# A change to a kernel

A Trainium2 kernel in raw Bass. Each change is traced through the code before it is run; then its result is given, and at the end why.

## The inputs

From the reference program:

~~~python
D_MODEL = 1024
BATCH = 1
SEQ = 256
DEPTH = 2
POOL_WINDOWS = (2, 4, 8, 16)
POOL_GROUPS = len(POOL_WINDOWS)
POOL_GROUP_DIM = D_MODEL // POOL_GROUPS
POOL_WIDTH = POOL_GROUPS * POOL_GROUP_DIM
ATTN_GROUPS = ((128, 1), (512, 4), (2048, 16))
HEADS_PER_GROUP = 4
N_HEADS = HEADS_PER_GROUP * len(ATTN_GROUPS)
HEAD_DIM = D_MODEL // 8
ATTN_WIDTH = N_HEADS * HEAD_DIM
ATTN_OUT = HEADS_PER_GROUP * HEAD_DIM
Q_BLOCK = 64
NEG_INF = -1e30
N_BUCKETS = 32
MAX_DISTANCE = 1024
D_FF = ((8 * D_MODEL // 3 + 255) // 256) * 256
CONV_WIDTH = 3
EPS = 1e-6
SPLITS = [int(s) for s in np.cumsum([POOL_WIDTH, ATTN_WIDTH, ATTN_WIDTH, ATTN_WIDTH, D_MODEL])]
IN_WIDTH = POOL_WIDTH + 3 * ATTN_WIDTH + 2 * D_MODEL
N_EVEN = (DEPTH + 1) // 2
N_ODD = DEPTH // 2
HGRN_DIM = D_MODEL // 2
HGRN_HEAD_DIM = 128
HGRN_HEADS = HGRN_DIM // HGRN_HEAD_DIM
HGRN_CHUNK = 64
S5_DIM = D_MODEL - HGRN_DIM
S5_GROUP = 16
S5_GROUPS = S5_DIM // S5_GROUP
S5_STATE = 64
S5_DT_MIN = 1e-3
def setup_inputs(seed=0):
    out = dict(first_inputs(seed))
    for name, value in second_inputs(seed + 1).items():
        if name != "x":
            out[name + "_2"] = value
    return out
def setup_inputs(seed=0):
    import zlib
    import numpy as np
    out = dict(_drawn_inputs(seed))
    spreads = {}
    factors = {'pool_scale': 2.943,
     'conv_b': 5.437,
     'norm_mix_g_2': 2.71,
     'norm_ffn_g_2': 2.87,
     'final_norm_g_2': 8.29,
     'hgrn_norm_g_2': 6.321,
     's5_a_re_2': 64.0,
     's5_a_im_2': 32.088,
     's5_log_dt_2': 31.768,
     's5_b_re_2': 43.904,
     's5_b_im_2': 45.08,
     's5_c_re_2': 44.056,
     's5_c_im_2': 44.656,
     's5_b_glu_2': 8.0,
     'mla_q_norm_g_2': 8.0,
     'mla_kv_norm_g_2': 8.0,
     'ffn_conv_b_2': 4.167}
    for name, (base, spread) in spreads.items():
        noise = np.random.default_rng([zlib.crc32(name.encode()), seed]).standard_normal(out[name].shape)
        drawn = base * np.exp(spread * noise) if base else spread * noise
        out[name] = __import__('jax').numpy.asarray(drawn.astype(out[name].dtype))
    for name, factor in factors.items():
        out[name] = (out[name] * factor).astype(out[name].dtype)
    return out
~~~

## The kernel

This version passes the check below. Parts that the changes do not touch are left out, as marked.

~~~python
from contextlib import ExitStack
import concourse.bass as bass
from concourse import mybir
import numpy as np
F32 = mybir.dt.float32
F32R = mybir.dt.float32r
I32 = mybir.dt.int32
ACT = mybir.ActivationFunctionType
ALU = mybir.AluOpType
AX = mybir.AxisListType
P = 128
S = 256
ST = S // P
D = 1024
DC = D // P
DH = 128
SLOTS = 4
# ... lines 18 to 21 left out
BUCKETS, MAX_DISTANCE = 32, 1024
TAB = 2 * S - 1
FF = 2816
# ... lines 25 to 30 left out
RAW = 4
SPL = 3
BANK = 512
SG, SP_ = 32, 64
SC = SG * SP_ // P
# ... lines 36 to 38 left out
T5 = 4
# ... lines 40 to 46 left out
class Block:
    def __init__(self, kind, n, ncol, kc, tiles, banks, start=True, stop=True, halves=False, fixed=None):
        self.kind, self.n, self.ncol, self.kc, self.tiles, self.banks = kind, n, ncol, kc, tiles, banks
        self.halves, self.fixed = halves, fixed
        self.start, self.stop, self.used = start, stop, kc * ncol
def ftiles(cols, kc, x0=0):
    return [(t * S, "f", [(c, x0 + c) for c in range(kc)], t * P, P, 0) for t in range(cols // P)]
# ... lines 54 to 57 left out
def make_plan():
    plan = []
    def ffn(n):
        for j in range(PAIRS):
            plan.append(Block("up_a", n, 256, DC, htiles(256, DC), 2, halves=True))
            plan.append(Block("up_g", n, 256, DC, htiles(256, DC), 2, halves=True))
        for j in range(4):
            for k, (c0, kc) in enumerate(((0, 8), (8, 8), (16, 6))):
                plan.append(Block("down", n, 256, kc, htiles(256, kc, c0), 2, k == 0, k == 2, True))
    for layer in range(2):
        for kind in "vqkug":
# ... lines 69 to 77 left out
        plan += [Block("wb", layer, 512, 4, ftiles(512, 4), 2) for _ in range(2)]
# ... lines 79 to 91 stand in the diff
    uk = [Block("uk", 0, 512, 2, ftiles(512, 2), 2) for _ in range(2)]
# ... lines 93 to 96 left out
    out, last, bank = 0, [0] * 8, 0
# ... lines 98 to 103 left out
        bank = bank if b.fixed is None else b.fixed
        b.bank = bank
# ... lines 106 to 111 left out
PLAN = make_plan()
# ... lines 113 to 115 left out
def last(kind, n=0):
    return max(i for i, b in enumerate(PLAN) if b.kind == kind and b.n == n)
def first(kind, n=0):
    return next(i for i, b in enumerate(PLAN) if b.kind == kind and b.n == n)
def at(kind, j, n=0):
# ... lines 121 to 133 left out
CCOL, NCONST = {}, 0
# ... lines 135 to 137 left out
class Side:
    def __init__(self, eng, own):
        self.eng, self.own, self.given, self.taken, self.last = eng, own, {}, {}, None
    def give(self, ins, sem=None):
        sem = sem or self.own
        ins.then_inc(sem, 1)
        self.given[sem.name] = self.given.get(sem.name, 0) + 1
        self.last = (sem, self.given[sem.name])
        return ins
    def take(self, sem, events=1):
        self.taken[sem.name] = self.taken.get(sem.name, 0) + events
        self.eng.wait_ge(sem, self.taken[sem.name])
    def settle(self):
        self.eng.wait_ge(*self.last)
def two_blocks_kernel(nc, a):
    ctx = ExitStack()
    with ctx:
        base = [(nc.sbuf_base + 31) // 32 * 32]
        def region(size):
            at = base[0]
            base[0] += size
            return at
        def tile(name, at, shape, dt=F32):
            return nc.alloc_sbuf_tensor_at(name, shape, dt, offset=at)
        K = 1024
# ... lines 163 to 168 left out
        x_hi, x_lo = x_two[:, :, 0, :], x_two[:, :, 1, :]
        at_tmp = region(8 * K)
        tmp = tile("tmp", at_tmp, [P, DC, S])
        r_bm, r_hid, r_gate, r_att = region(24 * K), region(45568), region(16 * K), region(14 * K)
        par = tile("par", region(NPAR * 4 + 31 & ~31), [P, NPAR])
        cst = tile("cst", region(NCONST * 4 + 31 & ~31), [P, NCONST])
        ones = tile("ones", region(512), [P, P])
        small = tile("small", region(256), [P, 64])
        rstd = tile("rstd", region(2080), [P, 2 * S + 2])
        gg = tile("gg", region(32), [P, DC])
# ... lines 179 to 185 stand in the diff
        kt = tile("kt", r_hid + 12 * K, [P, HEADS, S])
# ... lines 187 to 203 left out
        xb_two = tile("xb_two", r_gate, [P, DC, 2, S], F32R)
# ... lines 205 to 214 stand in the diff
        es = tile("es", r_att + 4 * K, [P, SC, NK])
# ... lines 216 to 220 left out
        fe, key, qb, cum, dd, eb, enb, v2, sgate, smask = (
            tile(n, r_hid + 4 * K * j, [P, 4 * S]) for j, n in enumerate(names))
        up = tile("up", r_hid + 40 * K, [P, 4, T5, NK])
        am = tile("am", r_att + 8 * K, [P, 8, P])
        ket = tile("ket", r_bm + 4 * K, [P, 8, P])
# ... lines 226 to 243 left out
        tab = tile("tab", r_gate, [P, 2, SLOTS, TAB + 1])
# ... lines 245 to 250 stand in the diff
        G = ctx.enter_context(nc.psum_tensor("gemm", [P, 4 * BANK], F32))
        A = ctx.enter_context(nc.psum_tensor("aux", [P, 4 * BANK], F32))
        ident = cst[:, CCOL["ident"]:CCOL["ident"] + P]
# ... lines 254 to 260 left out
        mx, nm, sums, rs = small[:, 28:29], small[:, 29:30], small[:, 30:31], small[:, 31:32]
        m_mx, m_nm, m_sums, m_rs = ([small[:, 48 + 4 * n + 2 * k:50 + 4 * n + 2 * k] for k in range(2)] for n in range(4))
        def vec(name, c):
            return par[:, COL[name] + c:COL[name] + c + 1]
        def out_banks(b):
            at = (b.bank % 4) * BANK
            return (G if b.bank < 4 else A)[:, at:at + b.banks * BANK]
# ... lines 268 to 272 left out
        def sem(name):
            return ctx.enter_context(nc.semaphore(name))
        x_in, par_in, cst_in = sem("x_in"), sem("par_in"), sem("cst_in")
        s5_in, s5b_in, pos_in, hot_in, s5c_in = sem("s5_in"), sem("s5b_in"), sem("pos_in"), sem("hot_in"), sem("s5c_in")
        relb_in, bm_in = sem("relb_in"), sem("bm_in")
        tab_out = [sem(f"tab_out{j}") for j in range(GROUPS)]
        raw_in = [sem(f"raw_in{j}") for j in range(RAW)]
        out_done = sem("out_done")
        w_hi_ready, w_lo_ready = sem("w_hi_ready"), sem("w_lo_ready")
        mm_done = sem("mm_done")
        read_out = sem("read_out")
        act_own, dve_own, pool_own = sem("act_own"), sem("dve_own"), sem("pool_own")
        ones_ready = sem("ones_ready")
        x_f32, x_hi_ready, x_ready = sem("x_f32"), sem("x_hi_ready"), sem("x_ready")
        pair_squared, sums_ready = sem("pair_squared"), sem("sums_ready")
        sq_ready, ms_ready, rms_ready = sem("sq_ready"), sem("ms_ready"), sem("rms_ready")
# ... lines 289 to 298 left out
        conv_mid, conv_done, act_ready, act_scaled, y_hi, y_ready = (
# ... lines 300 to 307 stand in the diff
        rden_ready, lbd_ready, lbe_ready = sem("rden_ready"), sem("lbd_ready"), sem("lbe_ready")
        f_ready, ln_ready, cum_ready, eb_ready, qd_ready = (sem("f_ready"), sem("ln_ready"), sem("cum_ready"),
                                                            sem("eb_ready"), sem("qd_ready"))
        att_ready, am_ready, ket_psum, ket_ready = sem("att_ready"), sem("am_ready"), sem("ket_psum"), sem("ket_ready")
# ... lines 312 to 320 left out
        def _(sp):
            def load(dst, src, s):
                sp.dma_start(dst, src).then_inc(s, 16)
            load(h[:, :, :], a["x"].rearrange("(c p) s -> p c s", p=P), x_in)
            load(par[:, :], a["params"], par_in)
            def weights(i):
                b = PLAN[i]
                if i >= RAW:
                    sp.wait_ge(mm_done, i - RAW + 1)
# ... lines 330 to 339 left out
            def store_table(g):
                sp.wait_ge(tab_copied, g + 1)
                load(tab_dram[g * SLOTS:(g + 1) * SLOTS].rearrange("h p n -> p h n"), tab[:, g % 2, :, :], tab_out[g])
            def load_bias(s):
                if s == 0:
                    for s_ in tab_out:
                        sp.wait_ge(s_, 16)
                    sp.wait_ge(s5_kept, 1)
                for q in range(ST):
                    src = bass.AP(tab_dram.tensor, s * P * (TAB + 1) + S - 1 - q * P,
                                  [[TAB, P], [SLOTS * P * (TAB + 1), GROUPS], [1, S]])
                    load(bm[:, q, s, :].rearrange("p (g n) -> p g n", g=GROUPS), src, bm_in)
            for i in range(RAW, N):
                weights(i)
                if i in (8, 10, 12):
# ... lines 355 to 364 stand in the diff
                load(out[:, 2 * j:2 * j + 2, :], tmp[:, 2 * j:2 * j + 2, :], out_done)
            sp.wait_ge(out_done, 4 * 16)
# ... lines 367 to 373 stand in the diff
                pe.wait_ge(w_lo_ready, i + 1)
                if b.freed:
                    pe.wait_ge(read_out, b.freed)
                todo = dict(chunks_at)
                mm = None
# ... lines 379 to 381 left out
                for part in parts:
                    for at, (off, kind, pairs, c0, n, t) in enumerate(b.tiles):
                        o = (b.bank * BANK if b.banks else 0) + off
                        for k in part:
# ... lines 386 to 394 left out
                            else:
                                out = dst[:, o:o + n]
                                tok = slice(t * P, (t + 1) * P)
                                two = [(hi[:, xc, tok], wh[:, wc, c0:c0 + n]), (hi[:, xc, tok], wl[:, wc, c0:c0 + n]),
                                       (lo[:, xc, tok], wh[:, wc, c0:c0 + n])]
# ... lines 400 to 405 stand in the diff
                wh = w_hi[i % SPL][:, 0:b.used].rearrange("p (c n) -> p c n", c=b.kc)
                wl = w_lo[i % RAW][:, 0:b.used].rearrange("p (c n) -> p c n", c=b.kc)
                pe.wait_ge(w_lo_ready, i + 1)
                if b.freed:
                    pe.wait_ge(read_out, b.freed)
# ... lines 411 to 428 left out
            def mean_square(chunks, outs):
                me.take(sq_ready)
                mm = None
                for cs, o in zip(chunks, outs):
                    for k, c in enumerate(cs):
                        mm = pe.matmul(A[:, o:o + S], ones[:, :], tmp[:, c, :], start=k == 0, stop=k == len(cs) - 1,
                                       skip_group_check=True)
                me.give(mm, ms_ready)
# ... lines 437 to 453 left out
            def ffn(n, between=()):
# ... lines 455 to 461 left out
                for j in range(12):
                    wait = {0: {0: (y_ready, 4)}, 1: {8: (y_ready, 4)}, 2: {16: (y_ready, 3)}}.get(j, ())
# ... lines 464 to 500 left out
            def mixer(layer):
# ... lines 502 to 535 left out
                for j in range(4):
# ... lines 537 to 567 stand in the diff
            i = first("eu")
# ... lines 569 to 589 left out
            def s5_from_inputs():
                me.take(bu_read)
                for g in range(4):
                    for d in range(T5):
                        pe.matmul(A[:, g * S + d * NK:(g + 1) * S], s5_k[:, g, d, :, :], up[:, g, 0:T5 - d, :],
# ... lines 595 to 601 stand in the diff
                        o = g * S + c * NK
                        for part in range(2):
                            for q in range(4):
                                m = pe.matmul(A[32 * q:32 * q + 32, o + 1:o + NK], s5_cw[:, part, 4 * g + q, c, :],
                                              s5_t[2 * part][:, 4 * g + q, 0:NK - 1], start=False, stop=part == 1,
                                              skip_group_check=True, tile_position=(0, 32 * q))
# ... lines 608 to 622 left out
            def chunk_state(n):
                if n == 0:
                    me.take(ket_ready)
                    pe.wait_ge(read_out, PLAN[first("ei") + 1].out)
# ... lines 627 to 633 left out
            def chunk_outputs():
                me.take(st_ready, 2)
                m = None
                for c in range(4):
                    for t in range(ST):
# ... lines 639 to 641 left out
                        for n in range(2 * t, 2 * t + 2):
                            if n:
                                oo = o + (n % 2) * CH
# ... lines 645 to 655 stand in the diff
            gemm(i + 4, x_hi, x_lo)
            s5_from_inputs()
# ... lines 658 to 675 stand in the diff
                m = None
                for c in cs:
                    m = pe.matmul(A[:, o:o + S], ones[:, :], sqm[:, c, :], start=c == cs[0], stop=c == cs[-1],
                                  skip_group_check=True)
# ... lines 680 to 688 left out
            def turned_q(j):
                pe.wait_ge(read_out, PLAN[at("uq", j)].out)
# ... lines 691 to 699 left out
            pe.wait_ge(read_out, PLAN[first("mp") + 1].out)
# ... lines 701 to 785 left out
        def _(act):
# ... lines 787 to 795 left out
            def split_next(i):
                split(i + SPL)
# ... lines 798 to 800 left out
            def hi(dst, src, scale=1.0):
                me.take(x_f32)
                me.give(act.activation(dst, src, ACT.Copy, scale=scale), x_hi_ready)
            def root(outs):
                me.take(ms_ready)
                for k, (dst, off, width, count_) in enumerate(outs):
                    ins = act.activation(dst, A[:, off:off + width], ACT.Sqrt, bias=eps, scale=1.0 / count_)
                me.give(ins, rms_ready)
            def feed(j, g, xh=x_hi, x=h, sq=tmp):
                for c in (2 * j, 2 * j + 1):
                    ins = act.activation(xh[:, c, :], x[:, c, :], ACT.Copy, scale=g(c))
                me.give(ins, x_hi_ready)
                me.give(act.activation(sq[:, 2 * j:2 * j + 2, :], x[:, 2 * j:2 * j + 2, :], ACT.Square), pair_squared)
            def named(name):
                return lambda c: vec(name, c)
            def feed_after(i, g, xh=x_hi, step=1, then=lambda k: None):
                for j in range(4):
                    for k in range(step - 1):
                        split_next(i + step * j + k)
                        then(step * j + k)
                    act.wait_ge(read_out, PLAN[i + step * j + step - 1].out)
                    feed(j, g, xh)
                    split_next(i + step * j + step - 1)
                    then(step * j + step - 1)
# ... lines 825 to 868 left out
            def mixer(layer):
# ... lines 870 to 896 left out
                act.wait_ge(mm_done, ip + 1)
# ... lines 898 to 940 left out
# ... lines 941 to 952 stand in the diff
                    ins = act.activation(sq2[:, c, :], h[:, c, :], ACT.Square, scale=vec("norm_f", c))
                me.give(ins, sq_ready)
# ... lines 955 to 963 stand in the diff
# ... lines 964 to 976 left out
            def sigmoid_in(j):
                act.wait_ge(gate_in, 19 + j)
                me.give(act.activation(sgate[:, j * BANK:(j + 1) * BANK], fe[:, j * BANK:(j + 1) * BANK], ACT.Tanh,
                                       scale=0.5), gate_ready)
# ... lines 981 to 990 left out
# ... lines 991 to 1024 stand in the diff
            root([(rstd[:, 0:S], 0, S, D)])
            def latents(j, cs, name, c0):
                act.wait_ge(read_out, PLAN[i + j].out)
# ... lines 1028 to 1060 left out
            for j in range(4):
                act.wait_ge(read_out, PLAN[i + j].out)
# ... lines 1063 to 1065 left out
            def squares(i):
                for j in range(4):
                    split_all(i + 3 * j, 3)
                    act.wait_ge(read_out, PLAN[i + 3 * j + 2].out)
# ... lines 1070 to 1073 left out
        def _(v):
# ... lines 1075 to 1083 left out
            def split_next(i):
                split(i + SPL)
            def lo(dst, src, hi_, scale=1.0):
                me.take(x_hi_ready)
                me.give(v.scalar_tensor_tensor(out=dst, in0=src, scalar=scale, in1=hi_.bitcast(F32), op0=ALU.mult,
                                               op1=ALU.subtract), x_ready)
# ... lines 1090 to 1092 left out
            def feed(j, g, xh=x_hi, xl=x_lo, x=h):
                me.take(x_hi_ready)
                for c in (2 * j, 2 * j + 1):
                    ins = v.scalar_tensor_tensor(out=xl[:, c, :], in0=x[:, c, :], scalar=g(c), in1=xh[:, c, :].bitcast(F32),
                                                 op0=ALU.mult, op1=ALU.subtract)
                me.give(ins, x_ready)
            def named(name):
                return lambda c: vec(name, c)
            def add_feed(i, g, xh=x_hi, xl=x_lo, step=1, then=lambda k: None):
                for j in range(4):
                    for k in range(step - 1):
                        split_next(i + step * j + k)
                        then(step * j + k)
                    add_h(i + step * j + step - 1, j)
                    me.settle()
                    if g is not None:
                        feed(j, g, xh, xl)
                    split_next(i + step * j + step - 1)
            def root(width=S):
                me.take(rms_ready)
                me.give(v.reciprocal(rstd[:, 0:width], rstd[:, 0:width]), rstd_ready)
                me.settle()
            def by_token(dst, i, chunks=2, r=0):
                scale = rstd[:, r:r + S].rearrange("p (o s) -> p o s", o=1).to_broadcast([P, chunks, S])
                me.give(v.tensor_tensor(dst, scale, psum(i)[:, 0:chunks * S].rearrange("p (c s) -> p c s", c=chunks),
                                        ALU.mult), read_out)
# ... lines 1119 to 1339 left out
            mixer(0)
# ... lines 1341 to 1347 stand in the diff
                me.settle()
                for q in range(4):
                    rows = slice(32 * q, 32 * q + 32)
# ... lines 1351 to 1355 left out
            me.give(v.reciprocal(rf[:, :], rf[:, :]))
# ... lines 1357 to 1362 stand in the diff
            me.give(v.reciprocal(rstd[:, 0:S], rstd[:, 0:S]))
# ... lines 1364 to 1377 left out
            def values(j):
                p = psum(i + 6 + j)
                for t in range(ST):
                    ins = v.tensor_scalar(v24[:, t, j * S:(j + 1) * S], p[:, t * S:(t + 1) * S], rstd[:, S + t:S + t + 1],
# ... lines 1382 to 1388 stand in the diff
                me.take(gate_ready)
                g = sgate[:, j * BANK:(j + 1) * BANK]
                gated(g, g, fe[:, j * BANK:(j + 1) * BANK])
            def chunk_state(n):
# ... lines 1393 to 1425 left out
            def s5_rotate_back():
# ... lines 1427 to 1433 left out
                me.give(v.tensor_tensor(t3, t2, es_, ALU.mult))
# ... lines 1435 to 1441 stand in the diff
            split_next(i + 1)
# ... lines 1443 to 1457 left out
            me.settle()
# ... lines 1459 to 1464 stand in the diff
            values(0)
# ... lines 1466 to 1468 left out
            v.tensor_tensor(enb[:, :], enb[:, :], key[:, :], ALU.mult)
# ... lines 1470 to 1475 stand in the diff
            for r in (0, CH):
                ins = v.copy_predicated(am[r:r + CH, :, r:r + CH],
# ... lines 1478 to 1517 stand in the diff
            root()
# ... lines 1519 to 1640 left out
        def _(g):
# ... lines 1642 to 1645 left out
            def sum_squares(between=()):
                me.take(pair_squared)
                for j in range(1, 4):
                    if between:
                        between[j - 1]()
                    me.take(pair_squared)
                    tt(tmp[:, 0:2, :], tmp[:, 0:2, :], tmp[:, 2 * j:2 * j + 2, :], ALU.add, sums_ready if j == 3 else None)
# ... lines 1653 to 1689 left out
            def by_group(x):
                return x.rearrange("p (g q) n -> p g q n", q=4)
            def wide(x):
                return by_group(x.rearrange("p (t o) -> p t o", o=1).to_broadcast([P, SC, 32]))
            def half(out, a, x, b, y, op, extra, signal=None):
# ... lines 1695 to 1721 stand in the diff
                g.memset(es[:, :, 0:1], 0.0)
# ... lines 1723 to 1754 left out
            for layer in range(2):
# ... lines 1756 to 1758 left out
                    sum_squares()
# ... lines 1760 to 1765 stand in the diff
                    for k in range(j + 1):
                        step = 1 << k
                        length -= step
                        dst = pool_w[k % 2]
# ... lines 1770 to 1774 left out
                    if j == 0:
                        g.wait_ge(mm_done, first("v", layer) + 2)
                    for c in range(2):
                        me.give(g.tensor_tensor(tmp[:, 2 * j + c, :], src[:, c, o:o + S], inv_count(j), ALU.mult))
# ... lines 1779 to 1794 stand in the diff
# ... lines 1795 to 1813 left out
    half = BUCKETS // 2
# ... lines 1815 to 1849 left out
def _weights(a):
# ... lines 1851 to 1859 left out
    for b in PLAN:
# ... lines 1861 to 1866 left out
        elif b.kind in base:
# ... lines 1868 to 1876 left out
        elif b.kind in even:
            w = e_in[:, even[b.kind] + j * 256:even[b.kind] + (j + 1) * 256]
# ... lines 1879 to 1886 stand in the diff
            two = uq[:, 2 * j:2 * j + 2]
            w = np.concatenate([two[:, 0, :128], two[:, 1, :128], two[:, 0, 128:], two[:, 1, 128:]], axis=1)
        elif b.kind in ("uk", "uv"):
# ... lines 1890 to 1893 left out
        elif b.kind in ("up_a", "up_g"):
# ... lines 1895 to 1919 left out
    s5_b = np.zeros((P, 2, SC, 32), np.float32)
    s5_c = np.zeros((P, 2, SC, 32), np.float32)
# ... lines 1922 to 1926 left out
    s5_d = np.zeros((P, 4, T5, 32), np.float32)
# ... lines 1928 to 1946 left out
~~~

## The check

Each version is built for the chip and then run in the instruction-level simulator with its race detector on. The run must end, and the outputs must be finite and agree with the reference within bounds. A version can fail by a data race, a semaphore race, a deadlock, NaN or inf, wrong values, a read of memory that it has not written, or a refusal by the build. The simulator fills memory that was never written with NaN and refuses most reads of bytes that still belong to an earlier tile.

## Change 1, to the kernel above

~~~diff
--- before.py
+++ after.py
@@ -79,13 +79,13 @@
         plan += [Block("wa", layer, 256, DC, ftiles(256, DC), 1) for _ in range(4)]
         plan += [Block("wo", layer, 256, DC, ftiles(256, DC), 1) for _ in range(4)]
         ffn(layer)
-    for kind in ("eu", "eu", "ef", "ef", "eq", "eq", "ei", "ei", "eg", "glu", "eg"):
+    for kind in ("eu", "eu", "ef", "ef", "eq", "eq", "ei", "ei", "eg", "eg", "glu"):
         if kind == "glu":
             plan.append(Block("glu", 0, 512, 4, ftiles(512, 4, 4), 2))
         else:
             plan.append(Block(kind, 0, 256, DC, ttiles(256, DC) if kind == "ei" else ftiles(256, DC), 1))
-    plan += [Block("eo", 0, 512, 4, ftiles(512, 4, 4), 2, True, False, fixed=2 * j) for j in range(2)]
-    plan += [Block("eo", 0, 256, 4, ftiles(256, 4), 1, False, True, fixed=j) for j in range(4)]
+    plan += [Block("eo", 0, 512, 4, ftiles(512, 4, 4 if j < 2 else 0), 2, j < 2, j >= 2, fixed=2 * (j % 2))
+             for j in range(4)]
     ffn(2)
     plan += [Block("mp", 0, 256, DC, ftiles(256, DC), 1) for _ in range(3)]
     uq = [Block("uq", 0, 384, 3, ftiles(384, 3, 3), 2) for _ in range(4)]
@@ -179,7 +179,7 @@
         cos_r = tile("cos_r", region(K), [P, 1, S])
         sin_r = tile("sin_r", region(K), [P, 1, S])
         s5_st = tile("s5_st", region(512), [P, 8, SC])
-        s5_c = tile("s5_c", region(4 * K), [P, 2, SC, 32])
+        s5_bc = tile("s5_bc", region(4 * K), [P, 2, SC, 32])
         assert base[0] <= nc.sbuf_usable_end, base[0]
         bm = tile("bm", r_bm, [P, ST, SLOTS, GROUPS * S])
         qt = tile("qt", r_hid, [P, HEADS, S])
@@ -205,10 +205,9 @@
         xb_hi, xb_lo = xb_two[:, :, 0, :], xb_two[:, :, 1, :]
         s5_v = tile("s5_v", r_bm, [P, 2, 4, T5, 4, 32])
         s5_w = s5_v.rearrange("p r g c q n -> p r g c (q n)")
-        s5_b = tile("s5_b", r_bm + 16 * K, [P, 2, SC, 32])
         s5_d = tile("s5_d", r_bm + 20 * K, [P, 4, T5, 32])
         s5_k = tile("s5_k", r_bm + 16 * K, [P, 4, T5, 4, 32])
-        s5_vtmp = tile("s5_vtmp", r_bm + 22 * K, [P, SC, 32])
+        s5_made = tile("s5_made", r_gate, [P, 2, 4, T5, 4, 32])
         s5_cw = tile("s5_cw", r_gate, [P, 2, SC, T5, 32])
         s5_tmp = tile("s5_tmp", r_att + 12 * K, [P, SC, 32])
         ec = tile("ec", r_att, [P, SC, NK])
@@ -245,6 +244,8 @@
         hot = tile("hot", r_att + 2 * K, [BUCKETS + 1, GROUPS * (TAB + 1)])
         relb = tile("relb", r_att + 8 * K, [BUCKETS + 1, HEADS])
         assert 7 * NB <= 24 * K and 13 * K + 3 * NB <= 24 * K
+        v_dram = nc.dram_tensor("s5_inputs", (P, 2 * SC * T5 * 32), F32, kind="Internal").ap()
+        cw_dram = nc.dram_tensor("s5_outputs", (P, 2 * SC * T5 * 32), F32, kind="Internal").ap()
         tab_dram = nc.dram_tensor("bias_table", (HEADS, P, TAB + 1), F32, kind="Internal").ap()
         pool_w = [tile(f"pool_w{j}", region(2176), [P, 2, S + 2 * PADT]) for j in range(2)]
         assert base[0] <= nc.sbuf_usable_end, base[0]
@@ -300,8 +301,11 @@
             sem("conv_mid"), sem("conv_done"), sem("act_ready"), sem("act_scaled"), sem("y_hi"), sem("y_ready"))
         low_ready, x_scaled, gated_ready = sem("low_ready"), sem("x_scaled"), sem("gated_ready")
         gate_in, rf_ready, rstd_ready, ms2_ready = sem("gate_in"), sem("rf_ready"), sem("rstd_ready"), sem("ms2_ready")
-        s5d_in, v_ready, cw_ready, k_psum, k_kept = (sem("s5d_in"), sem("v_ready"), sem("cw_ready"), sem("k_psum"),
-                                                     sem("k_kept"))
+        s5d_in, k_psum, k_kept = sem("s5d_in"), sem("k_psum"), sem("k_kept")
+        v_made, v_out, v_in = sem("v_made"), sem("v_out"), sem("v_in")
+        cw_made, cw_out, cw_in = sem("cw_made"), sem("cw_out"), sem("cw_in")
+        o_scaled, head_ready, heads_spread, pair_done, h_added = (
+            sem("o_scaled"), sem("head_ready"), sem("heads_spread"), sem("pair_done"), sem("h_added"))
         w_psum, w_kept, up_ready = sem("w_psum"), sem("w_kept"), sem("up_ready")
         e_ready, smask_ready, am_zero = sem("e_ready"), sem("smask_ready"), sem("am_zero")
         h_normed, h_ready = sem("h_normed"), sem("h_ready")
@@ -355,10 +359,22 @@
                     store_table((i - 8) // 2)
                 if 14 <= i < 14 + SLOTS:
                     load_bias(i - 14)
+                if i == 20:
+                    load(s5_bc[:, :, :, :], a["s5_b"], s5b_in)
+                if i == first("v", 1) + 11:
+                    sp.wait_ge(v_made, 1)
+                    load(v_dram, s5_made.rearrange("p r g c q n -> p (r g c q n)"), v_out)
+                    load(s5_bc[:, :, :, :], a["s5_c"], s5c_in)
+                if i == first("v", 1) + 18:
+                    sp.wait_ge(cw_made, 1)
+                    load(cw_dram, s5_cw.rearrange("p r t c n -> p (r t c n)"), cw_out)
                 if i == first("pool", 1) + RAW:
-                    load(s5_b[:, :, :, :], a["s5_b"], s5b_in)
-                    load(s5_c[:, :, :, :], a["s5_c"], s5c_in)
-                    load(s5_d[:, :, :], a["s5_d"], s5d_in)
+                    sp.wait_ge(v_out, 16)
+                    load(s5_v.rearrange("p r g c q n -> p (r g c q n)"), v_dram, v_in)
+                    load(s5_d[:, :, :, :], a["s5_d"], s5d_in)
+                if i == first("wo", 1) + RAW:
+                    sp.wait_ge(cw_out, 16)
+                    load(s5_cw.rearrange("p r t c n -> p (r t c n)"), cw_dram, cw_in)
             out = a["out"].rearrange("(c p) s -> p c s", p=P)
             for j in range(4):
                 sp.wait_ge(final_ready, j + 1)
@@ -367,7 +383,7 @@
         @block.tensor
         def _(pe):
             me = Side(pe, None)
-            def gemm(i, hi, lo, chunks_at=(), dst=G):
+            def gemm(i, hi, lo, chunks_at=(), dst=G, middle=False):
                 b = PLAN[i]
                 wh = w_hi[i % SPL][:, 0:b.used].rearrange("p (c n) -> p c n", c=b.kc)
                 wl = w_lo[i % RAW][:, 0:b.used].rearrange("p (c n) -> p c n", c=b.kc)
@@ -400,6 +416,8 @@
                             for m, (lhs, rhs) in enumerate(two):
                                 mm = pe.matmul(out, lhs, rhs, start=fresh and m == 0, stop=end and m == 2,
                                                skip_group_check=True)
+                        if middle and at == 1:
+                            me.give(mm, pair_done)
                 me.give(mm, mm_done)
             def gemm_halves(i, both, chunks_at=()):
                 b = PLAN[i]
@@ -537,31 +555,35 @@
                     gemm(first("wa", layer) + j, po_h, po_l, {0: (x_ready, 1), 4: (x_ready, 1)} if j == 0 else ())
                 for j in range(4):
                     gemm(first("wo", layer) + j, ph, pl, BY_PAIR if j == 0 else ())
-                ffn(layer, {1: s5_within, **{2 + b: lambda b=b: s5_turned(b) for b in range(8)}} if layer else {})
-            def s5_within():
-                me.take(v_ready)
-                pe.wait_ge(s5d_in, 16)
-                pe.wait_ge(s5c_in, 16)
-                pe.matmul(A[:, 0:BANK], ident, s5_d.rearrange("p g d n -> p (g d n)"), start=True, stop=False,
-                          skip_group_check=True)
+                ffn(layer, {j: lambda j=j: s5_part(j) for j in range(9)} if layer else {})
+            def s5_part(j):
+                if j < 4:
+                    s5_within(j)
+                if j:
+                    s5_turned(j - 1)
+            def s5_within(g):
+                if g == 0:
+                    pe.wait_ge(v_in, 16)
+                    pe.wait_ge(s5d_in, 16)
+                    pe.wait_ge(cw_made, 1)
+                    pe.matmul(A[:, 0:BANK], ident, s5_d.rearrange("p g d n -> p (g d n)"), start=True, stop=False,
+                              skip_group_check=True)
                 m = None
-                for g in range(4):
-                    for d in range(T5):
-                        o = (4 * g + d) * 32
-                        for part in range(2):
-                            for q in range(4):
-                                m = pe.matmul(A[32 * q:32 * q + 32, o:o + 32], s5_v[:, part, g, T5 - 1 - d, q, :],
-                                              s5_c[:, part, 4 * g + q, :], start=False, stop=part == 1,
-                                              skip_group_check=True, tile_position=(0, 32 * q))
-                me.give(m, k_psum)
+                for d in range(T5):
+                    o = (4 * g + d) * 32
+                    for part in range(2):
+                        for q in range(4):
+                            m = pe.matmul(A[32 * q:32 * q + 32, o:o + 32], s5_v[:, part, g, T5 - 1 - d, q, :],
+                                          s5_bc[:, part, 4 * g + q, :], start=False, stop=part == 1,
+                                          skip_group_check=True, tile_position=(0, 32 * q))
+                if g == 3:
+                    me.give(m, k_psum)
             def s5_turned(b):
-                if b == 1:
-                    me.take(k_kept)
-                if b >= 2:
+                if b:
                     me.take(w_kept)
-                o, m = ((b + 1) % 2) * BANK, None
-                for k in range(4):
-                    m = pe.transpose(A[:, o + k * P:o + (k + 1) * P], s5_w[:, b // 4, b % 4, k, :], ident)
+                m = None
+                for c in range(T5):
+                    m = pe.transpose(A[:, BANK + c * P:BANK + (c + 1) * P], s5_w[:, b % 2, b // 2, c, :], ident)
                 me.give(m, w_psum)
             for layer in range(2):
                 mixer(layer)
@@ -595,7 +617,7 @@
                                   start=g % 2 == 0 and d == 0, stop=False, skip_group_check=True)
             def s5_from_states():
                 me.take(s_ready)
-                me.take(cw_ready)
+                pe.wait_ge(cw_in, 16)
                 m = None
                 for g in range(4):
                     for c in range(T5):
@@ -645,11 +667,29 @@
                                 m = pe.matmul(A[:, oo:oo + CH], st[:, n - 1, c, :], q4[:, c, n * CH:(n + 1) * CH],
                                               start=False, stop=n % 2 == 1, skip_group_check=True)
                 me.give(m, o_ready)
+            def heads_squared():
+                me.take(sq_ready)
+                m = None
+                for c in range(4):
+                    m = pe.matmul(A[32 * c:32 * c + 32, 2 * BANK:2 * BANK + S], ones[:, 0:32], tmp[:, c, :],
+                                  start=True, stop=True, skip_group_check=True, tile_position=(0, 32 * c))
+                me.give(m, ms_ready)
+            def spread_heads():
+                me.take(head_ready)
+                me.take(o_scaled)
+                m = None
+                for c in range(4):
+                    rows = slice(32 * c, 32 * c + 32)
+                    m = pe.matmul(A[:, c * BANK:c * BANK + S], smask[rows, 0:P], dd[rows, 0:S],
+                                  start=True, stop=True, skip_group_check=True, tile_position=(32 * c, 0))
+                me.give(m, heads_spread)
             gemm(i, x_hi, x_lo, BY_PAIR)
-            me.take(w_kept, 2)
+            me.take(w_kept)
+            me.take(k_kept)
             norm(tokens=False)
+            gemm(i + 1, x_hi, x_lo)
             sums_of_squares(sq2, DC, pairs=1, bank=1, tokens=False, ready=ms2_ready)
-            for j in range(1, 4):
+            for j in range(2, 4):
                 gemm(i + j, x_hi, x_lo)
             token_columns()
             s5_state_inputs()
@@ -658,18 +698,21 @@
             for j in range(5, 8):
                 gemm(i + j, x_hi, x_lo)
             s5_from_states()
+            gemm(i + 8, x_hi, x_lo)
             chunk_scores()
-            chunk_state(0)
-            gemm(i + 8, x_hi, x_lo)
-            chunk_state(1)
+            gemm(i + 9, x_hi, x_lo)
+            for n in range(3):
+                chunk_state(n)
             me.take(am_ready)
             gemm(first("glu"), xb_hi, xb_lo, {4: (x_ready, 1)})
-            chunk_state(2)
             chunk_outputs()
-            mean_square([[0], [1], [2], [3]], [2 * BANK, 2 * BANK + S, 3 * BANK, 3 * BANK + S])
-            gemm(i + 10, x_hi, x_lo)
-            for j in range(6):
-                gemm(first("eo") + j, xb_hi, xb_lo, {0: {4: (x_ready, 1)}, 2: {0: (x_ready, 1)}}.get(j, ()))
+            heads_squared()
+            ie = first("eo")
+            gemm(ie, xb_hi, xb_lo, {4: (x_ready, 1)})
+            spread_heads()
+            gemm(ie + 1, xb_hi, xb_lo)
+            gemm(ie + 2, xb_hi, xb_lo, {0: (x_ready, 1)}, middle=True)
+            gemm(ie + 3, xb_hi, xb_lo, middle=True)
             ffn(2)
             def latent_sums(cs, o, tokens=None):
                 me.take(sq_ready)
@@ -941,12 +984,11 @@
             ffn(0, lambda i: feed_after(i, named("norm1.1"), step=3))
             mixer(1)
             def s5_turned(k):
-                b = k - 2
+                b = k - 1
                 if 0 <= b < 8:
                     me.take(w_psum)
-                    o = ((b + 1) % 2) * BANK
-                    me.give(act.activation(s5_w[:, b // 4, b % 4, :, :].rearrange("p c n -> p (c n)"),
-                                           A[:, o:o + BANK], ACT.Copy), w_kept)
+                    me.give(act.activation(s5_w[:, b % 2, b // 2, :, :].rearrange("p c n -> p (c n)"),
+                                           A[:, BANK:2 * BANK], ACT.Copy), w_kept)
             def feed_two(i):
                 feed_after(i, lambda c: gg[:, c:c + 1], step=3, then=s5_turned)
                 for c in range(DC):
@@ -955,9 +997,9 @@
             ffn(1, feed_two)
             i = first("eu")
             root([(rf[:, :], 0, S, D)])
+            split_next(i)
             me.take(rf_ready)
             me.give(act.activation(rstd[:, 0:S], rstd[:, 0:S], ACT.Sqrt, bias=eps, scale=1.0 / D), rms_ready)
-            split_next(i)
             for c in range(DC):
                 ins = act.activation(h[:, c, :], h[:, c, :], ACT.Copy, scale=vec("norm_f", c))
             me.give(ins, h_normed)
@@ -991,34 +1033,48 @@
             act.activation(enb[:, :], cum[:, :], ACT.Exp, scale=-1.0)
             me.give(act.activation(dd[:, :], dd[:, :], ACT.Exp), eb_ready)
             split_next(i + 7)
-            me.take(ket_psum)
-            me.give(act.activation(ket.rearrange("p k n -> p (k n)"), A[:, 2 * BANK:4 * BANK], ACT.Copy), ket_ready)
             me.take(ys_ready)
             me.give(act.activation(tmp[:, 4:8, :].rearrange("p g (n c) -> p g n c", c=T5),
                                    A[:, 0:2 * BANK].rearrange("p (g c n) -> p g n c", g=4, c=T5), ACT.Gelu_apprx_tanh))
             me.settle()
             me.give(act.activation(xb_hi[:, 4:8, :], tmp[:, 4:8, :], ACT.Copy), x_hi_ready)
+            split_next(i + 8)
             act.wait_ge(h_ready, 1)
             sigmoid_in(0)
-            split_next(i + 8)
+            me.take(ket_psum)
+            me.give(act.activation(ket.rearrange("p k n -> p (k n)"), A[:, 2 * BANK:4 * BANK], ACT.Copy), ket_ready)
+            split_next(i + 9)
+            sigmoid_in(1)
             ig = first("glu")
             p = psum(ig)
             for k in range(4):
                 ins = act.activation(z_second[:, k * S:(k + 1) * S], p[:, k * S:(k + 1) * S], ACT.Tanh, bias=hbglu[:, k:k + 1],
                                      scale=0.5)
             me.give(ins, gate_ready)
+            split_next(ig)
             hi(xb_hi[:, 4:8, :], tmp[:, 4:8, :], 0.5)
-            split_next(ig)
             me.take(o_ready)
             me.give(act.activation(tmp[:, 0:4, :].rearrange("p c s -> p (c s)"), A[:, 0:2 * BANK], ACT.Square), sq_ready)
-            root([(dd[:, 0:BANK], 2 * BANK, BANK, DH), (dd[:, BANK:2 * BANK], 3 * BANK, BANK, DH)])
-            sigmoid_in(1)
-            split_next(i + 10)
-            hi(xb_hi[:, 0:4, :], tmp[:, 0:4, :])
+            root([(dd[:, 0:S], 2 * BANK, S, DH)])
+            for c in range(4):
+                ins = act.activation(key[:, c * S:(c + 1) * S], A[:, c * S:(c + 1) * S], ACT.Copy, scale=vec("hgrn_g", c))
+            me.give(ins, o_scaled)
             ie = first("eo")
             split_next(ie)
+            hi(xb_hi[:, 0:4, :], tmp[:, 0:4, :])
             split_next(ie + 1)
-            feed_after(ie + 2, named("ffn.0"))
+            def feed_pair(j):
+                if j % 2:
+                    act.wait_ge(read_out, PLAN[ie + 2 + j // 2].out)
+                else:
+                    me.take(h_added)
+                feed(j, named("ffn.0"))
+            feed_pair(0)
+            feed_pair(1)
+            split_next(ie + 2)
+            feed_pair(2)
+            feed_pair(3)
+            split_next(ie + 3)
             ffn(2, lambda i: feed_after(i, named("mix.1"), step=3))
             i = first("mp")
             split_next(i)
@@ -1341,7 +1397,7 @@
             ffn(0, named("norm1.1"))
             mixer(1)
             def s5_within(k):
-                if k != 1:
+                if k != 4:
                     return
                 me.take(k_psum)
                 me.give(v.memset(s5_k[:, :, :, :, :], 0.0))
@@ -1357,6 +1413,7 @@
             me.settle()
             me.give(v.tensor_tensor(rf2[:, :], rf[:, :], rf[:, :], ALU.mult))
             me.settle()
+            split_next(i)
             me.take(ms2_ready)
             me.give(v.tensor_tensor(rstd[:, 0:S], rf2[:, :], A[:, BANK:BANK + S], ALU.mult), rf_ready)
             me.take(rms_ready)
@@ -1382,7 +1439,7 @@
                                           None, ALU.mult)
                 me.give(ins, read_out)
             def gate_block(j):
-                by_token(fe[:, j * BANK:(j + 1) * BANK].rearrange("p (c s) -> p c s", c=2), i + (8, 10)[j])
+                by_token(fe[:, j * BANK:(j + 1) * BANK].rearrange("p (c s) -> p c s", c=2), i + 8 + j)
                 me.settle()
                 me.give(v.tensor_copy(small[:, 42:43], small[:, 0:1]), gate_in)
             def gate_times(j):
@@ -1435,7 +1492,6 @@
                 me.settle()
                 me.give(v.tensor_tensor(t3, t3, extra, ALU.add), s_ready)
             chunked(0)
-            split_next(i)
             chunked(1)
             me.settle()
             me.give(v.tensor_copy(small[:, 43:44], small[:, 0:1]), up_ready)
@@ -1459,6 +1515,7 @@
             c16 = cum.rearrange("p (c s) -> p c s", s=CH)
             last = c16[:, :, CH - 1:CH].to_broadcast([P, 16, CH])
             me.give(v.tensor_tensor(dd.rearrange("p (c s) -> p c s", s=CH), last, c16, ALU.subtract), cum_ready)
+            v.memset(smask[:, 0:P], 1.0 / 32)
             me.take(tok_ready)
             me.give(v.tensor_copy(rstd[:, S:S + 2], G[:, 3 * BANK:3 * BANK + S].rearrange("p (t n) -> p t n", t=ST)[:, :, 0]))
             me.settle()
@@ -1470,6 +1527,8 @@
             me.give(v.tensor_tensor(dd[:, :], dd[:, :], key[:, :], ALU.mult), qd_ready)
             values(1)
             split_next(i + 7)
+            lo(xb_lo[:, 4:8, :], tmp[:, 4:8, :], xb_hi[:, 4:8, :])
+            gate_block(0)
             me.take(att_ready)
             me.take(am_zero)
             att = G[:, 3 * BANK:4 * BANK].rearrange("p (k n) -> p k n", n=CH)
@@ -1478,40 +1537,51 @@
                                         ccausal[r:r + CH, :].rearrange("p (o n) -> p o n", o=1).to_broadcast([CH, 8, CH]),
                                         att[r:r + CH, :, :])
             me.give(ins, am_ready)
+            split_next(i + 8)
+            gate_block(1)
             chunk_state(0)
-            lo(xb_lo[:, 4:8, :], tmp[:, 4:8, :], xb_hi[:, 4:8, :])
-            gate_block(0)
             chunk_state(1)
-            split_next(i + 8)
+            chunk_state(2)
             gate_times(0)
+            gate_times(1)
+            split_next(i + 9)
             me.take(gate_ready)
             z = tmp[:, 4:8, :].rearrange("p c s -> p (c s)")
             gated(z, z_second[:, :], z, x_f32)
             me.settle()
             me.give(v.tensor_copy(small[:, 46:47], small[:, 0:1]), read_out)
-            chunk_state(2)
             lo(xb_lo[:, 4:8, :], tmp[:, 4:8, :], xb_hi[:, 4:8, :], 0.5)
             split_next(first("glu"))
             me.take(rms_ready)
-            me.give(v.reciprocal(dd[:, :], dd[:, :]))
-            gate_block(1)
+            me.give(v.reciprocal(dd[:, 0:S], dd[:, 0:S]), head_ready)
+            me.take(o_scaled)
             me.settle()
-            for c in range(4):
-                cs = slice(c * S, (c + 1) * S)
-                ins = v.scalar_tensor_tensor(out=key[:, cs], in0=A[:, c * S:(c + 1) * S],
-                                             scalar=vec("hgrn_g", c), in1=dd[:, cs], op0=ALU.mult, op1=ALU.mult)
-            me.give(ins)
-            gate_times(1)
-            me.settle()
-            me.give(v.scalar_tensor_tensor(out=tmp[:, 0:4, :].rearrange("p c s -> p (c s)"), in0=key[:, :], scalar=0.5,
-                                           in1=sgate[:, :], op0=ALU.mult, op1=ALU.mult), x_f32)
-            split_next(i + 10)
-            lo(xb_lo[:, 0:4, :], tmp[:, 0:4, :], xb_hi[:, 0:4, :])
+            me.give(v.scalar_tensor_tensor(out=key[:, :], in0=key[:, :], scalar=0.5, in1=sgate[:, :], op0=ALU.mult,
+                                           op1=ALU.mult))
             ie = first("eo")
             split_next(ie)
+            me.take(heads_spread)
+            me.settle()
+            me.give(v.tensor_tensor(tmp[:, 0:4, :], key.rearrange("p (c s) -> p c s", c=4),
+                                    A.rearrange("p (c n) -> p c n", c=4)[:, :, 0:S], ALU.mult), x_f32)
+            lo(xb_lo[:, 0:4, :], tmp[:, 0:4, :], xb_hi[:, 0:4, :])
             split_next(ie + 1)
             me.take(h_ready)
-            add_feed(ie + 2, named("ffn.0"))
+            def add_pair(j):
+                b = PLAN[ie + 2 + j // 2]
+                if j % 2:
+                    v.wait_ge(mm_done, ie + 3 + j // 2)
+                else:
+                    me.take(pair_done)
+                hh = h[:, 2 * j:2 * j + 2, :].rearrange("p c s -> p (c s)")
+                me.give(v.tensor_tensor(hh, hh, out_banks(b)[:, (j % 2) * BANK:(j % 2 + 1) * BANK], ALU.add),
+                        read_out if j % 2 else h_added)
+                me.settle()
+                feed(j, named("ffn.0"))
+            for j in range(4):
+                add_pair(j)
+            split_next(ie + 2)
+            split_next(ie + 3)
             ffn(2, named("mix.1"))
             i = first("mp")
             split_next(i)
@@ -1695,27 +1765,25 @@
                 tt(out, x, wide(a), ALU.mult)
                 tt(extra, y, wide(b), ALU.mult)
                 tt(out, out, extra, op, signal)
-            def s5_inputs(j, part):
-                if (j, part) == (T5 - 1, 0):
-                    g.wait_ge(s5b_in, 16)
-                a, b = (kr_, ki_) if j == T5 - 1 else (lr, li)
-                src = [by_group(s5_b[:, k, :, :]) if j == T5 - 1 else s5_v[:, k, :, j + 1, :, :] for k in range(2)]
-                extra = by_group(s5_vtmp[:, :, :])
-                if part == 0:
-                    half(s5_v[:, 0, :, j, :, :], a, src[0], b, src[1], ALU.subtract, extra)
-                else:
-                    half(s5_v[:, 1, :, j, :, :], a, src[1], b, src[0], ALU.add, extra, v_ready if j == 0 else None)
-            def s5_minus():
+            extra = by_group(pool_w[0].rearrange("p a b -> p (a b)")[:, 0:SC * 32].rearrange("p (t n) -> p t n", t=SC))
+            def s5_inputs():
+                g.wait_ge(s5b_in, 16)
+                for j in range(T5 - 1, -1, -1):
+                    new = j == T5 - 1
+                    a, b = (kr_, ki_) if new else (lr, li)
+                    re, im = (by_group(s5_bc[:, k, :, :]) if new else s5_made[:, k, :, j + 1, :, :] for k in range(2))
+                    half(s5_made[:, 0, :, j, :, :], a, re, b, im, ALU.subtract, extra)
+                    half(s5_made[:, 1, :, j, :, :], a, im, b, re, ALU.add, extra, None if j else v_made)
+            def s5_outputs():
+                g.wait_ge(v_out, 16)
                 g.wait_ge(s5c_in, 16)
-                me.give(g.tensor_scalar(s5_c[:, 1, :, :], s5_c[:, 1, :, :], -1.0, None, ALU.mult))
-                me.settle()
-            def s5_outputs(j, part):
-                src = [by_group(s5_cw[:, k, :, j - 1, :] if j else s5_c[:, k, :, :]) for k in range(2)]
-                out, extra = by_group(s5_cw[:, part, :, j, :]), by_group(s5_tmp[:, :, :])
-                if part == 0:
-                    half(out, lr, src[0], li, src[1], ALU.add, extra)
-                else:
-                    half(out, lr, src[1], li, src[0], ALU.subtract, extra, cw_ready if j == T5 - 1 else None)
+                me.give(g.tensor_scalar(s5_bc[:, 1, :, :], s5_bc[:, 1, :, :], -1.0, None, ALU.mult))
+                me.settle()
+                for j in range(T5):
+                    re, im = (by_group(s5_cw[:, k, :, j - 1, :] if j else s5_bc[:, k, :, :]) for k in range(2))
+                    half(by_group(s5_cw[:, 0, :, j, :]), lr, re, li, im, ALU.add, extra)
+                    half(by_group(s5_cw[:, 1, :, j, :]), lr, im, li, re, ALU.subtract, extra,
+                         cw_made if j == T5 - 1 else None)
             def turns():
                 one = [x.rearrange("p (t o) -> p t o", o=1) for x in (m4, c4, s4)]
                 g.memset(ec[:, :, 0:1], 1.0)
@@ -1760,6 +1828,9 @@
                 else:
                     g.wait_ge(tab_ready, GROUPS)
                 me.give(g.memset(ub[:, :, :], 0.0), u_zero)
+                if layer:
+                    s5_inputs()
+                    s5_outputs()
                 for j in range(4):
                     g.wait_ge(read_out, PLAN[first("u", layer) + j].out)
                     src, length = ub[:, 2 * j:2 * j + 2, :], S + 2 * PADT
@@ -1779,16 +1850,9 @@
                     me.settle()
                     me.give(g.tensor_tensor(tmp[:, 2 * j:2 * j + 2, :], tmp[:, 2 * j:2 * j + 2, :],
                                             ub[:, 2 * j:2 * j + 2, PADT:PADT + S], ALU.subtract), pooled)
-            for j in (3, 2, 1, 0):
-                for part in range(2):
-                    s5_inputs(j, part)
-            s5_minus()
-            g.wait_ge(read_out, PLAN[first("wo", 1)].out)
-            sum_squares([lambda: s5_outputs(0, 0), lambda: s5_outputs(0, 1), lambda: s5_outputs(1, 0)])
+            sum_squares()
             ffn(1)
-            for j in range(1, T5):
-                for part in range(j == 1, 2):
-                    s5_outputs(j, part)
+            me.settle()
             turns()
             sum_squares()
             g.wait_ge(read_out, PLAN[first("down", 1) + 11].out)
@@ -1879,8 +1943,8 @@
         elif b.kind == "glu":
             w = a["s5_w_glu_2"][0]
         elif b.kind == "eo":
-            r, c0 = (512, 512 * j) if j < 2 else (0, 256 * (j - 2))
-            w = a["even_w_out_2"][0][r:r + 512, c0:c0 + b.ncol]
+            r, c0 = 512 * (j < 2), 512 * (j % 2)
+            w = a["even_w_out_2"][0][r:r + 512, c0:c0 + 512]
         elif b.kind == "mp":
             w = mla[:, cols]
         elif b.kind == "uq":
~~~

### Trace

1. Hunks in order.
- Plan: `eg, eg, glu`; four 512-wide `eo` blocks at fixed banks 0, 2, 0, 2.
- Tiles: `s5_bc` (4 KiB) renames `s5_c`; `s5_made` and `s5_cw` both sit at `r_gate`; `s5_b` and `s5_vtmp` go; two DRAM buffers come.
- Semaphores: `v_made/v_out/v_in`, `cw_made/cw_out/cw_in`, five for the heads and the `eo` pairs.
- SP: loads and spills at i = 20, v1+11, v1+18, pool1+RAW, wo1+RAW.
- PE: `middle`, `s5_part`, `heads_squared`, `spread_heads`, new tail order.
- ACT, DVE: same tail order, `feed_pair`, `add_pair`.
- GpSimd: S5 products made at the start of mixer 1.
- Host: `eo` weight slices.

2. Sizes. `s5_made` is 2·4·4·4·32 = 4096 floats, 16 KiB, exactly `r_gate`. `s5_cw` is 2·16·4·32 = 4096, also 16 KiB. `extra` takes 512 of `pool_w[0]`'s 544 floats. The resident SBUF total does not grow.

3. Who fills `s5_bc`? SP loads `s5_b` at i = 20; GpSimd waits `g.wait_ge(s5b_in, 16)`. SP overwrites it with `s5_c` only after `sp.wait_ge(v_made, 1)`, and GpSimd negates one half after `s5c_in`. PE reads it in `s5_within(0)` after `pe.wait_ge(cw_made, 1)`, which the last `half` raises. That chain holds.

4. `s5_made` lifetime: the final product gives `v_made`; SP then issues `load(v_dram, s5_made..., v_out)`. GpSimd starts writing `s5_cw` over the same bytes after `g.wait_ge(v_out, 16)`. The read has landed by then. SP waits `v_out` again before reading `v_dram`. Closed by those two waits.

5. `s5_cw` lifetime: GpSimd gives `cw_made` at j = 3. SP at v1+18 waits it and issues `load(cw_dram, s5_cw..., cw_out)`. Every use of `cw_out` is in the diff, since it is a new name. The only wait is `sp.wait_ge(cw_out, 16)` at i = wo1+RAW. The reload there writes `r_gate` again.
Question: does anything else write `r_gate` between the spill and that wait? The old code wrote `s5_cw` only after `g.wait_ge(read_out, PLAN[first("wo", 1)].out)`, and the new one reloads only once block wo1 is multiplied (`weights(wo1+4)` waits `mm_done` ≥ wo1+1). The bytes are therefore apparently occupied by the mixer's gate until `wo`, and the DRAM round trip has a purpose only if they are overwritten in the window. The gate writes stand in lines left out, but those lines are unchanged and cannot contain a wait on `cw_out`.

6. Can the gate writer be ordered behind that DMA another way? The weights of blocks after v1+18 are issued by SP after the spill, each with one of the four `raw_in`. Their chain (raw, split, gemm, gate write) proves that the spill was issued, and that `cw_made` was reached. It may not prove that it finished reading: the Trainium skill's DMA page says that completion is not FIFO per issuing engine, and that only a DMA's full increment tells that all its data has landed. The table in layer 0 differs: `load_bias(0)` waits every `tab_out` at i = 14 before later weights go out. No equivalent wait stands after v1+18. The spill's read of `s5_cw` and the mixer's write to `r_gate` are left unordered.

7. `s5_v` reload at pool1+RAW writes `r_bm` 0 to 16 KiB, `s5_d` 20 to 22 KiB. The old code loaded `s5_b` and `s5_d` over `bm` at that very point, including bytes of slots 2 and 3. Other tenants of the lower 16 KiB are in lines left out. PE waits `v_in` and `s5d_in`.

8. PE loop in ffn 1. j = 0: `s5_within(0)`. j = 3: `s5_within(3)` then `s5_turned(2)`. j = 8: `s5_turned(7)`. ACT overwrites group b//2 after `w_psum`; group 1 (b = 2) is overwritten after j = 3, and was read at j = 1. `w_kept` is given 8 times and taken 7 + 1 times. Transposes stay in A bank 1, so bank 0's accumulation bits survive. At k = 4, after `k_psum`, `s5_k` covers `s5_d`, already consumed, and then DVE reads bank 0.

9. Deadlock at the spills? SP at v1+11 waits `v_made`, which needs i = 20's load and the layer-1 norm, with weights up to v1+11 already issued. `u_zero` is given before `s5_inputs`. SP at v1+18 waits `cw_made`, which needs `v_out` and `s5c_in`, issued at v1+11. No cycle is seen.

10. Tail order. PE: i+8, `chunk_scores`, i+9, three `chunk_state`, `am_ready`, glu. ACT: `x_hi_ready`, split, `sigmoid_in(0)`, `ket_ready`. DVE: `lo`, `gate_block(0)`, `am_ready`, `gate_block(1)`. `sigmoid_in(0)` needs only gemm i+8, and `ket_ready` comes before the states. `gate_ready` is given for sigmoid 0, sigmoid 1, glu, and taken in the same order. It advances.

11. Heads. `heads_squared` fills four quadrants of A bank 2, one column tile each. ACT takes the root over 32 equal rows per head and DVE inverts into `dd`. `spread_heads` multiplies by 1/32 over 32 rows, giving the value back. Its row tiles write banks 0 to 3 separately, as the skill's PSUM page demands for row tiles. It waits `o_scaled`, given after ACT's reads of banks 0 to 2. DVE reads after `heads_spread`.

12. `eo`: blocks 0 and 1 start with chunks 4 to 7 in banks 0-1 and 2-3; blocks 2 and 3 finish with chunks 0 to 3. Host rows 512 then 0, columns 0 and 512, match. `pair_done` comes after tile 1, so DVE reads bank 0 while PE writes bank 1. `read_out` rises once per finishing block.

13. Weighing. The tail and transpose changes close. Step 6 leaves a DMA read of `r_gate` with no completion wait before the mixer's own writes there. The writer's line is hidden, and a simulator that keeps one queue in order would hide the fault, so doubt remains. The forecast is a data race on `s5_cw` during mixer 1.

Verdict before the run: it fails with a data race (chance of passing: 42 in 100).

### Result

The version passed the check. It also gave the right result on a Trainium2 chip.

## Why change 1 passed

A near version failed with a data race:

~~~text
PsumBankConflict: PSUM bank conflict (core 0): PE WRITE(aux) and the earlier PE WRITE(aux) both use PSUM bank 6, partitions 0-31, and nothing orders them: the earlier instruction is PE instruction #7110 and engine PE is only synchronized with PE instructions through #7061. PSUM collision: two Tensor Engine matmuls from different row tiles (stationary operands at SBUF partitions 0 and 32, tiling mode 32x128) write the same PSUM bank quadrant (partitions 0-127 and 0-127) without ordering. The PE array runs different row tiles of one tiling mode concurrently; on trn2 this is NRT error 1004 (PSUM_COLLISION) at 4 or more fp32 columns per matmul and silently wrong sums at 1-2 columns.
[cut]
~~~

From that version to this one:

~~~diff
--- before.py
+++ after.py
@@ -677,8 +677,9 @@
             def spread_heads():
                 me.take(head_ready)
+                me.take(o_scaled)
                 m = None
                 for c in range(4):
                     rows = slice(32 * c, 32 * c + 32)
-                    m = pe.matmul(A[:, 2 * BANK + c * S:2 * BANK + (c + 1) * S], smask[rows, 0:P], dd[rows, 0:S],
+                    m = pe.matmul(A[:, c * BANK:c * BANK + S], smask[rows, 0:P], dd[rows, 0:S],
                                   start=True, stop=True, skip_group_check=True, tile_position=(32 * c, 0))
                 me.give(m, heads_spread)
@@ -1562,6 +1563,6 @@
             me.take(heads_spread)
             me.settle()
-            me.give(v.tensor_tensor(tmp[:, 0:4, :].rearrange("p c s -> p (c s)"), key[:, :], A[:, 2 * BANK:4 * BANK],
-                                    ALU.mult), x_f32)
+            me.give(v.tensor_tensor(tmp[:, 0:4, :], key.rearrange("p (c s) -> p c s", c=4),
+                                    A.rearrange("p (c n) -> p c n", c=4)[:, :, 0:S], ALU.mult), x_f32)
             lo(xb_lo[:, 0:4, :], tmp[:, 0:4, :], xb_hi[:, 0:4, :])
             split_next(ie + 1)
~~~

The place that broke in the near version was `spread_heads`. Its four matmuls use `tile_position=(32 * c, 0)`, so they are four different row tiles, each writing all 128 partitions. The deciding rule is on the PSUM page, and the message repeats it: different row tiles of one tiling mode may not write one bank quadrant at once, and the order of issue on PE does not separate them.

The near version wrote `A[:, 2 * BANK + c * S:2 * BANK + (c + 1) * S]`. With S = 256 and a 512-column bank, c = 0 and c = 1 both fell in aux bank 2. Counting G as banks 0 to 3, that is PSUM bank 6, the bank in the message, with stationary partitions 0 and 32. By the same count c = 2 and c = 3 shared bank 7, a pair the message does not name.

This version writes `A[:, c * BANK:c * BANK + S]`, one bank per row tile, and DVE reads the matching columns through `[:, :, 0:S]`.

The move creates a second hazard. Aux banks 0 and 1 hold the head outputs that ACT copies with `A[:, c * S:(c + 1) * S]`. `me.take(o_scaled)` in `spread_heads` holds the writes until that copy is done, and `key` carries the values on. `heads_squared` may share bank 2, because its tiles are column tiles on separate quadrants.

The trace in hindsight. Step 6 went wrong, and step 13 with it. Step 5 inferred from the reload, with an "apparently", that something writes `r_gate` between `load(cw_dram, s5_cw..., cw_out)` and the wait on `cw_out`, and said that such writes stand in lines left out; the printed code neither shows nor refutes that. Step 6 went on to call the spill's read and those unseen writes "left unordered", and step 13 made a race of it. No writer, first write or wait was ever quoted. It is true that no single wait on `cw_out` stands before `sp.wait_ge(cw_out, 16)`, and that SP issue order is not completion. A race also needs a second access whose waits are known, and none had been shown. The printed code supported only an open question: the old wait on `PLAN[first("wo", 1)].out` hints that the bytes are in use up to `wo`, but not when that use begins. The runs report no race there; which order or absence of overlap protects the spill is not pinned by the message.

Step 11 was right: it put each row tile in its own bank and named `o_scaled`. Steps 8 and 12 recount correctly.

To carry over. When matmuls at different row tile positions are placed in PSUM, work out the bank of each output, and check that readers of any newly used bank are waited for. Before calling a moved DMA a race, name the second access and its waits.
